# A change to a kernel

A Trainium2 kernel in Tile. Each change is traced through the code before it is run; then its result is given, and at the end why.

## The inputs

From the reference program:

~~~python
D_MODEL = 1024
BATCH = 1
SEQ = 2048
DEPTH = 1
HEAD_DIM = 64
MIX_WIDTH = D_MODEL
FOX_HEADS = (MIX_WIDTH // 2) // HEAD_DIM
SWA_Q_HEADS = (MIX_WIDTH // 2) // HEAD_DIM
SWA_KV_HEADS = 2
SWA_GROUP = SWA_Q_HEADS // SWA_KV_HEADS
WINDOW = 128
Q_BLOCK = 128
ROPE_THETA = 10000.0
RMS_EPS = 1e-6
FOX_W = FOX_HEADS * HEAD_DIM
SWA_W = SWA_Q_HEADS * HEAD_DIM
SWA_KV_W = SWA_KV_HEADS * HEAD_DIM
IN_SIZES = (FOX_W, FOX_W, FOX_W, FOX_HEADS, FOX_W, SWA_W, SWA_KV_W, SWA_KV_W, SWA_W)
IN_WIDTH = FOX_W * 4 + FOX_HEADS + SWA_W * 2 + SWA_KV_W * 2
kernel_name = "hybrid_fox_swa_sink_parallel_heads"
_drawn_inputs = setup_inputs
def setup_inputs(seed: int = 0) -> dict:
    key = jax.random.key(seed)
    ks = jax.random.split(key, 12)
    x = jax.random.normal(ks[0], (BATCH, SEQ, D_MODEL), jnp.float32)
    c = jax.random.normal(ks[1], (BATCH, D_MODEL), jnp.float32)
    positions = jnp.broadcast_to(jnp.arange(SEQ, dtype=jnp.int32)[None, :], (BATCH, SEQ))
    w_ada = jax.random.normal(ks[2], (DEPTH, D_MODEL, 3 * D_MODEL), jnp.float32) * (0.5 * D_MODEL ** -0.5)
    b_ada = jax.random.normal(ks[3], (DEPTH, 3 * D_MODEL), jnp.float32) * 0.02
    g_pre = 1.0 + 0.1 * jax.random.normal(ks[4], (DEPTH, D_MODEL), jnp.float32)
    w_in = jax.random.normal(ks[5], (DEPTH, D_MODEL, IN_WIDTH), jnp.float32) * D_MODEL ** -0.5
    b_fgate = jax.random.uniform(ks[6], (DEPTH, FOX_HEADS), jnp.float32, 1.0, 4.0)
    sinks = jax.random.normal(ks[7], (DEPTH, SWA_Q_HEADS), jnp.float32)
    w_out = jax.random.normal(ks[8], (DEPTH, MIX_WIDTH, D_MODEL), jnp.float32) * MIX_WIDTH ** -0.5
    g_post = 1.0 + 0.1 * jax.random.normal(ks[9], (DEPTH, D_MODEL), jnp.float32)
    return {"x": x, "c": c, "positions": positions, "w_ada": w_ada, "b_ada": b_ada,
            "g_pre": g_pre, "w_in": w_in, "b_fgate": b_fgate, "sinks": sinks,
            "w_out": w_out, "g_post": g_post}
def setup_inputs(seed=0):
    import zlib
    import numpy as np
    out = dict(_drawn_inputs(seed))
    spreads = {}
    factors = {'sinks': 8.0}
    for name, (base, spread) in spreads.items():
        noise = np.random.default_rng([zlib.crc32(name.encode()), seed]).standard_normal(out[name].shape)
        drawn = base * np.exp(spread * noise) if base else spread * noise
        out[name] = __import__('jax').numpy.asarray(drawn.astype(out[name].dtype))
    for name, factor in factors.items():
        out[name] = (out[name] * factor).astype(out[name].dtype)
    return out
~~~

## The kernel

This version passes the check below. Parts that the changes do not touch are left out, as marked.

~~~python
import math
from contextlib import ExitStack
import concourse.bass as bass
import concourse.tile as tile
from concourse import mybir
from concourse.bass_isa import ReduceOp
from concourse.masks import make_identity
from concourse._compat import with_exitstack
F32 = mybir.dt.float32
F32R = mybir.dt.float32r
F16 = mybir.dt.float16
BF16 = mybir.dt.bfloat16
# ... lines 13 to 16 left out
P = 128
S = 2048
D = 1024
KT = D // P
NB = S // P
CH = 512
NCH = S // CH
HALF = 1024
EPS = 1e-6
PS_SCALE = 2.0 ** -25
NEG = -1.0e30
W_AHEAD = 400
EVAC_AHEAD = 1000
ROPE_AHEAD = 300
LIFT = 10.0 * math.log(2.0)
LIFT_A = 3.0 * math.log(2.0)
XA, XB, XC = 2.0 ** 15, 2.0 ** 6, 2.0 ** -5
XM, XR, VW = 66, 69, 129
TWO_PI = 2.0 * math.pi
OFF_QA, OFF_KA, OFF_VA, OFF_FA, OFF_ZA = 0, 512, 1024, 1536, 1544
OFF_QB, OFF_KB, OFF_VB, OFF_ZB = 2056, 2568, 2696, 2824
# ... lines 38 to 54 left out
):
    nc = tc.nc
    V, A, G, PE, SP = nc.vector, nc.scalar, nc.gpsimd, nc.tensor, nc.sync
# ... lines 58 to 60 left out
    PSUM = bass.MemoryType.PSUM
    dram = ctx.enter_context(tc.tile_pool(name="dram", bufs=1, space=DRAM))
    ph1 = ExitStack()
    ps_mm = ph1.enter_context(tc.tile_pool(name="ps_mm", bufs=2, space=PSUM, reuse_waits="tile"))
    ps_s = ph1.enter_context(tc.tile_pool(name="ps_s", bufs=2, space=PSUM, reuse_waits="tile"))
    ps_pv = ph1.enter_context(tc.tile_pool(name="ps_pv", bufs=2, space=PSUM, reuse_waits="tile"))
    const = ctx.enter_context(tc.tile_pool(name="const", bufs=1))
    small = ctx.enter_context(tc.tile_pool(name="small", bufs=4))
    o_d = [dram.tile([CH, D], F32, name=f"o_d{t}") for t in range(NCH)]
    z_d = dram.tile([KT, P, S], F32, name="z_d")
    gg_d = dram.tile([P, D], F32, name="gg_d")
    def sm(n, tag):
        return small.tile([P, n], F32, tag=tag, name=tag)
# ... lines 74 to 77 left out
    def rsqrt_mean(dst, ss, n):
# ... lines 79 to 84 left out
        for it in range(3):
            t = sm(n, "rs_t")
            V.tensor_tensor(t[:], y[:], y[:], op=ALU.mult)
            V.tensor_tensor(t[:], t[:], v[:], op=ALU.mult)
            V.tensor_scalar(t[:], t[:], -0.5, 1.5, op0=ALU.mult, op1=ALU.add)
            y2 = dst if it == 2 else sm(n, "rs_y")
            V.tensor_tensor(y2[:], y[:], t[:], op=ALU.mult)
            y = y2
# ... lines 93 to 100 stand in the diff
    pH = const.tile([P, 1], F32, name="pH")
    Gp = const.tile([P, KT], F32, name="Gp")
    Shp = const.tile([P, KT], F32, name="Shp")
    def load_w(pieces, name, width=P, dst=None, floor=None):
        raw = wpool.tile([P, KT, width], F32, tag=f"wraw{width}", name=f"wr_{name}")
        o = 0
        for col0, n in pieces:
            SP.dma_start(raw[:, :, o:o + n], w_in0[:, col0:col0 + n].rearrange("(k p) n -> p k n", p=P))
            o += n
        with tc.high_priority(offset=W_AHEAD):
# ... lines 111 to 114 left out
            pw = sm(1, "w_pw")
            pow2_floor(pw[:], mx2[:], "w_p2")
            if floor is not None:
                V.tensor_tensor(pw[:], pw[:], floor[:], op=ALU.max)
            sw = sm(1, "w_sw")
            V.reciprocal(sw[:], pw[:])
# ... lines 121 to 127 stand in the diff
    def kappa(pw, name):
        kap = const.tile([P, 1], F32, name=f"kap_{name}")
        V.tensor_scalar(kap[:], pw[:], pH[:], 0.125, op0=ALU.mult, op1=ALU.mult)
        return kap
    ident = const.tile([P, P], F32, name="ident")
    identb = const.tile([P, P], BF16, name="identb")
    identh = const.tile([P, P], F16, name="identh")
    dmaskT = const.tile([P, P], BF16, name="dmaskT")
    lift = const.tile([P, 1], F32, name="lift")
    pfl = const.tile([P, 1], F32, name="pfl")
    csum = const.tile([P, 8, NB], F32, name="csum")
    dmask = const.tile([P, P], BF16, name="dmask")
    bmask = const.tile([P, 2 * P], F32, name="bmask")
    bfg = const.tile([P, 8], F32, name="bfg")
    snk = const.tile([P, 8], F32, name="snk")
    with tc.tile_pool(name="start", bufs=1) as st, tc.tile_pool(name="xin", bufs=7) as xin, \
            tc.tile_pool(name="hst", bufs=3) as hst, tc.tile_pool(name="wad", bufs=2) as wad:
# ... lines 145 to 161 left out
        pt = ps_mm.tile([P, CH], F32, tag="mm", name="pt")
# ... lines 163 to 179 left out
        pm = ps_mm.tile([P, CH], F32, tag="mm", name="pm")
# ... lines 181 to 203 left out
        early = {}
        for ci in range(NCH):
# ... lines 206 to 246 left out
        with tc.high_priority(offset=ROPE_AHEAD):
# ... lines 248 to 301 left out
            pg = ps_mm.tile([P, CH], F32, tag="mm", name="pg")
# ... lines 303 to 318 left out
        pf = ps_mm.tile([P, NB, 2, 8], F32, tag="mm", name="pf")
# ... lines 320 to 337 left out
        pc = ps_mm.tile([P, CH], F32, tag="mm", name="pc")
        PE.matmul(pc[:, 0:P], triu[:], lsf, start=True, stop=True)
        PE.matmul(pc[:, P:2 * P], ones[:], lsf, start=True, stop=True)
        cm = st.tile([P, 2, NB, 8], F32, name="cm")
        V.tensor_copy(cm[:].rearrange("p a t h -> p (a t h)"), pc[:, 0:2 * P])
        tot = st.tile([P, 8], F32, name="tot")
        V.memset(tot[:], 0.0)
# ... lines 345 to 511 stand in the diff
        n = next(n for n in order_ if n not in held)
        order_.remove(n)
        order_.append(n)
# ... lines 515 to 571 stand in the diff
        for col0, n in pieces:
            SP.dma_start(raw[:, :, o:o + n], w_in0[:, col0:col0 + n].rearrange("(k p) n -> p k n", p=P))
            o += n
        wq[key] = [raw]
    def w_max(key):
        mx = sm(1, "w_mx")
        V.tensor_reduce(mx[:], wq[key][0][:], axis=AX.XY, op=ALU.max, apply_absolute_value=True)
# ... lines 579 to 585 stand in the diff
        if floor:
            V.tensor_tensor(pw[:], pw[:], pfl[:], op=ALU.max)
# ... lines 588 to 614 stand in the diff
            if k == 0:
                st_[0] = bank(True)
            whl, ps = wq[key], bk[st_[0]][:]
            for n, (a, b) in enumerate(((0, 0), (0, 1), (1, 0))):
# ... lines 619 to 633 stand in the diff
                SP.dma_start(T[0:64, 2:4, cols_], stg[64:128, :, :])
                SP.dma_start(T[64:128, 1, cols_], stg[0:64, 1, :])
# ... lines 636 to 654 stand in the diff
                cv2 = sm(NB, "a_cv")
                V.scalar_tensor_tensor(cv2[:], lk[:, :, col], -x_, cv[:], op0=ALU.mult, op1=ALU.add)
                cv = cv2
    def key_rows(hd, c_):
        ext_rows(lk[:, 4 * c_:4 * c_ + 4, :], Ts[hd % 2][64:XR, 2, c_ * CH:(c_ + 1) * CH])
    mxt = {}
    def max_units(hd, ci):
        T = Ts[hd % 2]
# ... lines 663 to 689 left out
        us = [lambda u=u, pc=pc: seg(u, pc) for u in range(4) for pc in range(ci + 1)]
        us[-1] = lambda f=us[-1]: (f(), rows())
        return us, ext
    class Step:
        def __init__(self, hd, ci, blocks, first, last):
            self.hd, self.ci, self.first, self.last = hd, ci, first, last
            self.blocks, o = [], 0
            for b in blocks:
                u0 = max(0, b - 4 * ci)
                self.blocks.append((b, u0, o))
                o += CH - u0 * P
            self.w = o
        def scores(self):
            T, ci = Ts[self.hd % 2], self.ci
            self.st = ps_st.tile([P, 2 * CH], F32, tag="st", name="sta")
            for b, u0, o in self.blocks:
                w = CH - u0 * P
                kb_ = slice(b * P, (b + 1) * P)
                qc = slice(ci * CH + u0 * P, (ci + 1) * CH)
                diag = b >= 4 * ci
                PE.matmul(self.st[:, o:o + w], T[:, 3, kb_], T[:, 1, qc], start=True, stop=False)
                PE.matmul(self.st[:, o:o + w], T[0:XR, 2, kb_], T[0:XR, 0, qc], start=False, stop=not diag)
                if diag:
# ... lines 713 to 722 stand in the diff
            hd, ph = self.hd, self.ph
            if self.first:
                self.po_[0] = ps_po.tile([P, 4, 65], F32, tag="po", name="poa")
            po = self.po_[0]
            for n, (b, u0, o) in enumerate(self.blocks):
                for u in range(u0, 4):
                    pq = slice(o + (u - u0) * P, o + (u - u0 + 1) * P)
                    PE.matmul(po[:, u, :], ph[:, 0, pq], vt[:, b, hd, 0:65],
                              start=(self.first and n == 0 and u == 0), stop=False)
                    PE.matmul(po[:, u, 0:64], ph[:, 0, pq], vt[:, b, hd, 65:VW], start=False, stop=False)
                    PE.matmul(po[:, u, :], ph[:, 1, pq], vt[:, b, hd, 0:65], start=False,
                              stop=(self.last and n == len(self.blocks) - 1))
# ... lines 735 to 741 stand in the diff
        po_ = {}
    steps = []
    for hd in range(8):
        for ci in range(NCH):
# ... lines 746 to 764 stand in the diff
            us, ext2 = max_units(hd, ci)
# ... lines 766 to 848 stand in the diff
                steps[s + 1].scores()
            stp_.exp32()
            tick()
            if s:
                steps[s - 1].low()
            for u in todo[:half]:
# ... lines 855 to 874 stand in the diff
        return ctx.enter_context(tc.tile_pool(name=name, bufs=bufs, side=side, reuse_waits="tile"))
    wo = out_pool("wo", 1, "right")
    wor = out_pool("wor", 2, "right")
    oin = out_pool("oin", 2, "left")
# ... lines 879 to 887 left out
    for t in range(NB):
        rows_ = slice(t * P, (t + 1) * P)
# ... lines 890 to 903 left out
        ss = sm(2, "y_ss")
        for n in range(2):
            py = ps_mm.tile([P, CH], F32, tag="mm", name="py")
# ... lines 907 to 921 left out
def kernel(**inputs):
# ... lines 923 to 929 left out
    for name in _INS:
        a = _np.ascontiguousarray(inputs[name])
        arrays[f"in_{name}_dram"] = a
        args.append(nc.dram_tensor(f"in_{name}_dram", a.shape, _mybir.dt.from_np(a.dtype), kind="ExternalInput").ap())
    freq = _np.array([[10000.0 ** (-(j % 32) / 32.0)] for j in range(P)], _np.float32)
    arrays["in_freq_dram"] = freq
    args.append(nc.dram_tensor("in_freq_dram", freq.shape, _mybir.dt.from_np(freq.dtype), kind="ExternalInput").ap())
# ... lines 937 to 943 left out
~~~

## The check

Each version is built for the chip and then run in the instruction-level simulator with its race detector on. The run must end, and the outputs must be finite and agree with the reference within bounds. A version can fail by a data race, a semaphore race, a deadlock, NaN or inf, wrong values, a read of memory that it has not written, or a refusal by the build. The simulator fills memory that was never written with NaN and refuses most reads of bytes that still belong to an earlier tile. Tile gives a tile its slot at its first write; tiles of one tag take their slots in the order in which the code first writes them, while other ready work may be reordered; a deadlock over slots is found when the kernel is built. The race detector takes semaphore waits and drains, with what follows from them, as order. Queue order serves between TensorE's matmuls and transposes, except in the row-tile case below; on another engine it does not order a compute instruction's write after an earlier compute instruction's read, whatever the distance. It also counts as data races, when nothing orders them, two engines on one PSUM bank and 32-partition quadrant, reads included; two matmuls from different row tiles of one tiling mode into one bank and quadrant; and two Pool instructions in which different Q7 cores both read or both write the same 16 partitions, the cores being counted from each operand's start partition. A wait on an engine's compute instruction covers its earlier compute instructions. Most reads of SBUF or PSUM bytes last written under another tensor's name are refused, padding included.

## Change 1, to the kernel above

~~~diff
--- before.py
+++ after.py
@@ -93,8 +93,9 @@
     right = ExitStack()
     hpool = right.enter_context(tc.tile_pool(name="hpool", bufs=1, side="right"))
     wpool = right.enter_context(tc.tile_pool(name="wpool", bufs=2, side="right"))
+    wpq = right.enter_context(tc.tile_pool(name="wpq", bufs=1, side="right"))
     swx = ExitStack()
-    swc = swx.enter_context(tc.tile_pool(name="swc", bufs=1, side="right"))
+    swc = swx.enter_context(tc.tile_pool(name="swc", bufs=1))
     hT = [hpool.tile([P, 2, KT, CH], F16, name=f"hT{i}") for i in range(NCH)]
     cosT = swc.tile([P, S], F32, name="cosT")
     sinT = swc.tile([P, S], F32, name="sinT")
@@ -121,7 +122,7 @@
             V.tensor_scalar(sw[:], sw[:], 2.0 ** 14, None, op0=ALU.mult)
             whl = dst
             if dst is None:
-                whl = wpool.tile([P, 2, KT, width], F16, tag=f"whl{width}", name=f"wh_{name}")
+                whl = (wpq if name == "kb" else wpool).tile([P, 2, KT, width], F16, tag=f"whl{width}", name=f"wh_{name}")
             A.activation(whl[:, 0], raw[:], AF.Identity, scale=sw[:])
             V.scalar_tensor_tensor(whl[:, 1], raw[:], sw[:], whl[:, 0], op0=ALU.mult, op1=ALU.subtract)
         return whl, pw
@@ -345,167 +346,10 @@
         for t in range(NB):
             V.tensor_tensor(csum[:, :, t], cm[:, 0, t, :], tot[:], op=ALU.add)
             V.tensor_tensor(tot[:], tot[:], cm[:, 1, t, :], op=ALU.add)
-    att = ExitStack()
-    swa = ExitStack()
-    def att_pool(name, bufs, stack=att):
-        return stack.enter_context(tc.tile_pool(name=name, bufs=bufs, reuse_waits="tile"))
-    op_ = att_pool("op", 2)
-    stp = att_pool("stp", 3)
-    abp = att_pool("abp", 4, swa)
-    kp = att_pool("kp", 5, swa)
-    vp = att_pool("vp", 3, swa)
-    php = att_pool("php", 4, swa)
-    ptp = att_pool("ptp", 3, swa)
-    def project(whl, evac):
-        for ci in range(NCH):
-            ps = ps_mm.tile([P, CH], F32, tag="mm", name="psmm")
-            for k in range(KT):
-                for n, (a, b) in enumerate(((0, 0), (0, 1), (1, 0))):
-                    PE.matmul(ps[:], whl[:, a, k, :], hT[ci][:, b, k, :],
-                              start=(k == 0 and n == 0), stop=(k == KT - 1 and n == 2))
-            with tc.high_priority(offset=EVAC_AHEAD):
-                evac(ci, ps)
-    def split_psum(ps, hi, lo):
-        A.activation(hi, ps, AF.Copy, scale=PS_SCALE)
-        V.scalar_tensor_tensor(lo, ps, PS_SCALE, hi, op0=ALU.mult, op1=ALU.subtract)
-    def stack_q(stg, dst, r0, o):
-        c_ = slice(o, o + CH)
-        SP.dma_start(dst[0:64, :, c_], stg[r0:r0 + 64, :, :])
-        SP.dma_start(dst[64:128, 0, c_], stg[r0:r0 + 64, 1, :])
-        SP.dma_start(dst[64:128, 1, c_], stg[r0:r0 + 64, 0, :])
-    def stack_k(stg, dst, r0, o):
-        SP.dma_start(dst[0:64, o:o + CH], stg[r0:r0 + 64, 0, :])
-        SP.dma_start(dst[64:128, o:o + CH], stg[r0:r0 + 64, 1, :])
-    def project_v(col0, name):
-        whl, pw = early.pop("vb") if name == "vb" else load_w([(col0, P)], name)
-        kap = kappa(pw, name)
-        tiles = []
-        def evac(ci, ps):
-            stg = stp.tile([P, 2, CH], F16, tag="st", name="stv")
-            split_psum(ps[:], stg[:, 0, :], stg[:, 1, :])
-            if ci % 2 == 0:
-                tiles.append(vp.tile([P, 2, 2, 4, P], F16, tag="v", name="vt"))
-            SP.dma_start_transpose(tiles[-1][:, ci % 2].rearrange("p a b c -> p (a b) c"),
-                                   stg[:].rearrange("p a n -> p (a n)"))
-        project(whl, evac)
-        return tiles, kap
-    def v_block(tiles, kb, hl):
-        return tiles[kb // 8][:, (kb // 4) % 2, hl, kb % 4, :]
-    def project_z(col0, kt, name):
-        whl, pw = load_w([(col0, P)], name)
-        cz = const.tile([P, 1], F32, name=f"cz_{name}")
-        V.tensor_scalar(cz[:], pw[:], pH[:], 2.0 ** -29, op0=ALU.mult, op1=ALU.mult)
-        def evac(ci, ps):
-            t = op_.tile([P, CH], F32, tag="tz", name="tz")
-            A.activation(t[:], ps[:], AF.Tanh, scale=cz[:])
-            V.scalar_tensor_tensor(t[:], t[:], 1.0, ps[:], op0=ALU.add, op1=ALU.mult)
-            SP.dma_start(z_d[kt, :, ci * CH:(ci + 1) * CH], t[:])
-        project(whl, evac)
-        return cz
-    with tc.tile_pool(name="swt", bufs=2, reuse_waits="tile") as swt, \
-            tc.tile_pool(name="sws", bufs=4, reuse_waits="tile") as sws:
-        def rope_evac(ci, ps, stg):
-            cols_ = slice(ci * CH, (ci + 1) * CH)
-            qf = swt.tile([P, CH], F32, tag="qf", name="qf")
-            A.activation(qf[:], ps[:], AF.Copy, scale=PS_SCALE)
-            qs = swt.tile([P, CH], F32, tag="qs", name="qs")
-            for r in range(4):
-                SP.dma_start(qs[32 * r:32 * r + 32, :], qf[32 * (r ^ 1):32 * (r ^ 1) + 32, :])
-            V.tensor_tensor(qf[:], qf[:], cosT[:, cols_], op=ALU.mult)
-            G.tensor_tensor(qs[:], qs[:], sinT[:, cols_], op=ALU.mult)
-            V.tensor_tensor(qf[:], qf[:], qs[:], op=ALU.add)
-            A.activation(stg[:, 0, :], qf[:], AF.Copy)
-            V.tensor_tensor(stg[:, 1, :], qf[:], stg[:, 0, :], op=ALU.subtract)
-        wk, pwk = early.pop("kb")
-        kap_k = kappa(pwk, "kb")
-        kst = [[kp.tile([P, HALF], F16, tag="k", name=f"kb{g}") for g in range(2)] for _ in range(2)]
-        def evac_kb(ci, ps):
-            stg = stp.tile([P, 2, CH], F16, tag="st", name="stk")
-            rope_evac(ci, ps, stg)
-            for g in range(2):
-                stack_k(stg, kst[ci // 2][g], 64 * g, (ci % 2) * CH)
-        project(wk, evac_kb)
-        vtl, kap_v = project_v(OFF_VB, "vb")
-        for j in range(4):
-            g = j // 2
-            wq, pwq = load_w([(OFF_QB + j * P, P)], f"qb{j}")
-            ab = {}
-            def evac_qb(ci, ps):
-                stg = stp.tile([P, 2, CH], F16, tag="st", name="stq")
-                rope_evac(ci, ps, stg)
-                for h in range(2):
-                    if ci % 2 == 0:
-                        ab[h, ci // 2] = abp.tile([P, 2, HALF], F16, tag="ab", name="ab")
-                    stack_q(stg, ab[h, ci // 2], 64 * h, (ci % 2) * CH)
-            project(wq, evac_qb)
-            kap_q = kappa(pwq, f"qb{j}")
-            cz = project_z(OFF_ZB + j * P, 4 + j, f"zb{j}")
-            scl = const.tile([P, 1], F32, name=f"scl_b{j}")
-            V.tensor_scalar(scl[:], kap_q[:], kap_k[:], 0.125, op0=ALU.mult, op1=ALU.mult)
-            fac = const.tile([P, 1], F32, name=f"fac_b{j}")
-            V.tensor_tensor(fac[:], kap_v[:], cz[:], op=ALU.mult)
-            for i in range(NB):
-                k0 = max(i - 1, 0)
-                w = (i + 1 - k0) * P
-                nk = w // P
-                moff = 2 * P - w
-                pss = ps_s.tile([P, 2, 2 * P], F32, tag="s", name="pss")
-                sm_ = sws.tile([P, 2, 2 * P], F32, tag="ss", name="sm_")
-                m = sm(2, "b_m")
-                for h in range(2):
-                    q = ab[h, i // 8]
-                    qo = (i % 8) * P
-                    spans = [(k0, i + 1)] if (k0 // 8 == i // 8) else [(k0, i), (i, i + 1)]
-                    for a_, b_ in spans:
-                        kk = kst[a_ // 8][g][:, (a_ % 8) * P:(a_ % 8) * P + (b_ - a_) * P]
-                        for n in range(2):
-                            PE.matmul(pss[:, h, (a_ - k0) * P:(b_ - k0) * P], q[:, n, qo:qo + P], kk,
-                                      start=(n == 0), stop=(n == 1))
-                    V.tensor_tensor_reduce(sm_[:, h, :w], pss[:, h, :w], bmask[:, moff:], scale=1.0, scalar=-3.0e38,
-                                           op0=ALU.add, op1=ALU.max, accum_out=m[:, h:h + 1])
-                snk2 = snk[:, 2 * j:2 * j + 2]
-                ms = sm(2, "b_ms")
-                V.scalar_tensor_tensor(ms[:], m[:], scl[:], snk2, op0=ALU.mult, op1=ALU.max)
-                nb_ = sm(2, "b_nb")
-                V.tensor_scalar(nb_[:], ms[:], -1.0, LIFT, op0=ALU.mult, op1=ALU.add)
-                es = sm(2, "b_es")
-                V.tensor_tensor(es[:], snk2, nb_[:], op=ALU.add)
-                A.activation(es[:], es[:], AF.Exp)
-                ph = php.tile([P, 2 * HALF], F16, tag="ph", name="phb")
-                rs = sm(2, "b_rs")
-                for h in range(2):
-                    A.activation(ph[:, h * w:(h + 1) * w], sm_[:, h, :w], AF.Exp, scale=scl[:], bias=nb_[:, h:h + 1])
-                    A.activation(sm_[:, h, :w], sm_[:, h, :w], AF.Exp, scale=scl[:], bias=nb_[:, h:h + 1],
-                                 accum_out=rs[:, h:h + 1])
-                V.tensor_tensor(ph[:, 2 * w:4 * w].rearrange("p (h k) -> p h k", h=2), sm_[:, :, :w],
-                                ph[:, 0:2 * w].rearrange("p (h k) -> p h k", h=2), op=ALU.subtract)
-                V.tensor_tensor(rs[:], rs[:], es[:], op=ALU.add)
-                rinv = sm(2, "b_ri")
-                V.reciprocal(rinv[:], rs[:])
-                ptt = ptp.tile([P, 16, P], F16, tag="pt", name="ptb")
-                SP.dma_start_transpose(ptt[:, :4 * nk, :], ph[:, :4 * w])
-                po = ps_pv.tile([P, 2, 64], F32, tag="pv", name="pob")
-                for h in range(2):
-                    for b in range(nk):
-                        for n, (pp_, vv) in enumerate(((0, 0), (0, 1), (1, 0))):
-                            PE.matmul(po[:, h, :], ptt[:, (pp_ * 2 + h) * nk + b, :],
-                                      v_block(vtl, k0 + b, vv)[:, 64 * g:64 * g + 64],
-                                      start=(b == 0 and n == 0), stop=(b == nk - 1 and n == 2))
-                on = op_.tile([P, P], F32, tag="on", name="on")
-                for h in range(2):
-                    V.tensor_scalar(on[:, h * 64:(h + 1) * 64], po[:, h, :], rinv[:, h:h + 1], fac[:],
-                                    op0=ALU.mult, op1=ALU.mult)
-                SP.dma_start(o_d[i // 4][(i % 4) * P:(i % 4 + 1) * P, (4 + j) * P:(5 + j) * P], on[:])
-    swx.close()
-    swa.close()
     ph1.close()
-    fox = ExitStack()
-    def fox_pool(name, bufs, **kw):
-        return fox.enter_context(tc.tile_pool(name=name, bufs=bufs, reuse_waits="tile", **kw))
-    ps_bk = fox_pool("ps_bk", 1, space=PSUM)
-    ps_st = fox_pool("ps_st", 2, space=PSUM)
-    ps_po = fox_pool("ps_po", 1, space=PSUM)
-    fxv = fox_pool("fxv", 1, side="right")
+    bkx = ExitStack()
+    ps_bk = bkx.enter_context(tc.tile_pool(name="ps_bk", bufs=1, space=PSUM, reuse_waits="tile"))
+    fxv = right.enter_context(tc.tile_pool(name="fxv", bufs=1, side="right"))
     bk = [ps_bk.tile([P, CH], F32, name=f"bk{n}") for n in range(3)]
     held, order_ = set(), [0, 1, 2]
     def bank(hold=False):
@@ -515,57 +359,20 @@
         if hold:
             held.add(n)
         return n
+    def release(n):
+        held.discard(n)
+        order_.remove(n)
+        order_.append(n)
     late = []
     def after(n, f):
         late.append([n, f])
     def tick():
-        now = [e for e in late if e[0] <= 1]
+        now = [f for n, f in late if n <= 1]
         late[:] = [[n - 1, f] for n, f in late if n > 1]
-        for _, f in now:
+        for f in now:
             f()
-    vt = fxv.tile([P, NB, 8, VW], F16, name="vt")
-    V.memset(vt[:, :, :, 64:65], 1.0)
-    kap_v = []
-    vx = ExitStack()
-    fxw = vx.enter_context(tc.tile_pool(name="fxw", bufs=1, reuse_waits="tile"))
-    whv = fxw.tile([P, 2, KT, 512], F16, name="whv")
-    def value_units(t):
-        st_ = {}
-        def unit(k):
-            if k == 0:
-                st_[0] = bank(True)
-            ci, o = t // 4, (t % 4) * P
-            for n, (a, b) in enumerate(((0, 0), (1, 0), (0, 1))):
-                PE.matmul(bk[st_[0]][:], hT[ci][:, a, k, o:o + P], whv[:, b, k, :],
-                          start=(k == 0 and n == 0), stop=(k == KT - 1 and n == 2))
-            if k == KT - 1:
-                pv8 = bk[st_[0]][:].rearrange("p (h d) -> p h d", h=8)
-                after(1, lambda: A.activation(vt[:, t, :, 0:64], pv8, AF.Copy, scale=PS_SCALE))
-                def lo():
-                    V.scalar_tensor_tensor(vt[:, t, :, 65:VW], pv8, PS_SCALE, vt[:, t, :, 0:64],
-                                           op0=ALU.mult, op1=ALU.subtract)
-                    held.discard(st_[0])
-                after(2, lo)
-        return [lambda k=k: unit(k) for k in range(KT)]
-    lk = fxv.tile([P, NB, XR], F16, name="lk")
-    V.memset(lk[:], 0.0)
-    V.memset(lk[:, :, 66:67], XA)
-    V.memset(lk[:, :, 67:68], XB)
-    lq = [fxv.tile([P, 4, XR], F16, name=f"lq{n}") for n in range(2)]
-    for n in range(2):
-        V.memset(lq[n][:], 0.0)
-        V.memset(lq[n][:, :, 64:65], XA)
-        V.memset(lq[n][:, :, 65:66], XB)
-        V.memset(lq[n][:, :, 68:69], XC)
-    def ext_rows(src, dst):
-        px = bk[bank()][:]
-        for u in range(4):
-            PE.matmul(px[0:XR, u * P:(u + 1) * P], src[:, u, :], identh[:], start=True, stop=True)
-        after(1, lambda: A.activation(dst, px[64:XR, :], AF.Copy))
-    fxq = fox_pool("fxq", 1, side="right")
-    fxz = fox_pool("fxz", 2, side="right")
-    Ts = [fxq.tile([P, 4, S], F16, name=f"T{n}") for n in range(2)]
     wq = {}
+    floors = {}
     def w_load(key, pieces):
         raw = wpool.tile([P, KT, P], F32, tag="wraw128", name=f"wr_{key}")
         o = 0
@@ -579,7 +386,7 @@
         mx2 = sm(1, "w_mx2")
         G.partition_all_reduce(mx2[:], mx[:], channels=P, reduce_op=ReduceOp.max)
         wq[key].append(mx2)
-    def w_split(key, floor, dst=None):
+    def w_split(key, floor):
         raw, mx2 = wq[key]
         pw = sm(1, "w_pw")
         pow2_floor(pw[:], mx2[:], "w_p2")
@@ -588,27 +395,39 @@
         sw = sm(1, "w_sw")
         V.reciprocal(sw[:], pw[:])
         V.tensor_scalar(sw[:], sw[:], 2.0 ** 14, None, op0=ALU.mult)
-        whl = dst
-        if dst is None:
-            whl = (wpool if floor else fxz).tile([P, 2, KT, P], F16, tag="whl128" if floor else "whlz",
-                                                 name=f"wh_{key}")[:]
+        whl = (wpq if key[0] == "q" else wpool).tile([P, 2, KT, P], F16, tag="whl128", name=f"wh_{key}")
         A.activation(whl[:, 0], raw[:], AF.Identity, scale=sw[:])
         V.scalar_tensor_tensor(whl[:, 1], raw[:], sw[:], whl[:, 0], op0=ALU.mult, op1=ALU.subtract)
         wq[key] = whl
         return pw
-    scl, isc, czs, facs = {}, {}, {}, {}
-    def w_split_qk(hd):
-        kap = kappa(w_split(f"qk{hd}", True), f"qk{hd}")
-        scl[hd] = const.tile([P, 1], F32, name=f"scl_a{hd}")
-        V.tensor_scalar(scl[hd][:], kap[:], kap[:], 0.125, op0=ALU.mult, op1=ALU.mult)
-        isc[hd] = const.tile([P, 1], F32, name=f"isc_a{hd}")
-        V.reciprocal(isc[hd][:], scl[hd][:])
-    def w_split_z(j):
-        pw = w_split(f"za{j}", False)
-        czs[j] = const.tile([P, 1], F32, name=f"cz_za{j}")
-        V.tensor_scalar(czs[j][:], pw[:], pH[:], 2.0 ** -29, op0=ALU.mult, op1=ALU.mult)
-        facs[j] = const.tile([P, 1], F32, name=f"fac_a{j}")
-        V.tensor_tensor(facs[j][:], kap_v[j][:], czs[j][:], op=ALU.mult)
+    scl, isc, czs, facs, kaps = {}, {}, {}, {}, {}
+    def col(name):
+        return const.tile([P, 1], F32, name=name)
+    def w_done(key):
+        kind, j = key[:2], key[2:]
+        pw = w_split(key, kind == "qk")
+        if kind == "qk":
+            kap = kappa(pw, key)
+            scl[key] = col(f"scl_{key}")
+            V.tensor_scalar(scl[key][:], kap[:], kap[:], 0.125, op0=ALU.mult, op1=ALU.mult)
+            isc[key] = col(f"isc_{key}")
+            V.reciprocal(isc[key][:], scl[key][:])
+        elif kind == "qb":
+            kap = kappa(pw, key)
+            scl[key] = col(f"scl_{key}")
+            V.tensor_scalar(scl[key][:], kap[:], kaps["kb"][:], 0.125, op0=ALU.mult, op1=ALU.mult)
+        elif kind == "va":
+            kaps[key] = kappa(pw, key)
+        else:
+            czs[key] = col(f"cz_{key}")
+            V.tensor_scalar(czs[key][:], pw[:], pH[:], 2.0 ** -29, op0=ALU.mult, op1=ALU.mult)
+            facs[key] = col(f"fac_{key}")
+            V.tensor_tensor(facs[key][:], kaps["vb" if kind == "zb" else f"va{j}"][:], czs[key][:], op=ALU.mult)
+    def pieces(key):
+        kind, j = key[:2], int(key[2:])
+        if kind == "qk":
+            return [(OFF_QA + j * 64, 64), (OFF_KA + j * 64, 64)]
+        return [({"qb": OFF_QB, "va": OFF_VA, "za": OFF_ZA, "zb": OFF_ZB}[kind] + j * P, P)]
     def proj_units(key, ci, evac):
         st_ = {}
         def unit(k):
@@ -619,15 +438,223 @@
                 PE.matmul(ps, whl[:, a, k, :], hT[ci][:, b, k, :],
                           start=(k == 0 and n == 0), stop=(k == KT - 1 and n == 2))
             if k == KT - 1:
-                evac(ps, lambda: held.discard(st_[0]))
+                evac(ps, lambda: release(st_[0]))
         return [lambda k=k: unit(k) for k in range(KT)]
+    def value_units(key, ci, hi, lo):
+        st_ = {}
+        def unit(n_):
+            if n_ == 0:
+                st_[0] = bank(True)
+            whl, ps = wq[key], bk[st_[0]][:]
+            u = n_ // 2
+            for k in range(4 * (n_ % 2), 4 * (n_ % 2) + 4):
+                for n, (a, b) in enumerate(((0, 0), (1, 0), (0, 1))):
+                    PE.matmul(ps[:, u * P:(u + 1) * P], hT[ci][:, a, k, u * P:(u + 1) * P], whl[:, b, k, :],
+                              start=(k == 0 and n == 0), stop=(k == KT - 1 and n == 2))
+            if n_ == 7:
+                pv4 = ps.rearrange("p (t h d) -> p t h d", t=4, h=2)
+                after(1, lambda: A.activation(hi, pv4, AF.Copy, scale=PS_SCALE))
+                def low():
+                    for h in range(2):
+                        V.scalar_tensor_tensor(lo[:, :, h], pv4[:, :, h], PS_SCALE, hi[:, :, h],
+                                               op0=ALU.mult, op1=ALU.subtract)
+                    release(st_[0])
+                after(2, low)
+        return [lambda n=n: unit(n) for n in range(8)]
+    def evac_z(kt, key, ci):
+        def evac(ps, free):
+            t = op_.tile([P, CH], F32, tag="tz", name="tz")
+            def mul():
+                V.scalar_tensor_tensor(t[:], t[:], 1.0, ps, op0=ALU.add, op1=ALU.mult)
+                free()
+                SP.dma_start(z_d[kt, :, ci * CH:(ci + 1) * CH], t[:])
+            after(1, lambda: A.activation(t[:], ps, AF.Tanh, scale=czs[key][:]))
+            after(2, mul)
+        return evac
+    vt = fxv.tile([P, NB, 8, VW], F16, name="vt")
+    lk = fxv.tile([P, NB, XR], F16, name="lk")
+    lq = [fxv.tile([P, 4, XR], F16, name=f"lq{n}") for n in range(2)]
+    for eng_, ap, val in ((V, vt[:, :, :, 64:65], 1.0), (V, lk[:], 0.0), (V, lk[:, :, 66:67], XA),
+                          (V, lk[:, :, 67:68], XB)):
+        eng_.memset(ap, val)
+    for n in range(2):
+        V.memset(lq[n][:], 0.0)
+        V.memset(lq[n][:, :, 64:65], XA)
+        V.memset(lq[n][:, :, 65:66], XB)
+        V.memset(lq[n][:, :, 68:69], XC)
+    def va_units(j, ci):
+        rows_ = slice(4 * ci, 4 * ci + 4)
+        heads = slice(2 * j, 2 * j + 2)
+        return value_units(f"va{j}", ci, vt[:, rows_, heads, 0:64], vt[:, rows_, heads, 65:VW])
+    swa = ExitStack()
+    def swa_pool(name, bufs, **kw):
+        return swa.enter_context(tc.tile_pool(name=name, bufs=bufs, reuse_waits="tile", **kw))
+    op_ = swa_pool("op", 2)
+    stp = swa_pool("stp", 2)
+    abp = swa_pool("abp", 6)
+    kvp = swa_pool("kvp", 1)
+    swt = swa_pool("swt", 1)
+    sws = swa_pool("sws", 2)
+    php = swa_pool("php", 3)
+    ptp = swa_pool("ptp", 3)
+    ps_s = swa_pool("ps_s", 3, space=PSUM)
+    ps_pv = swa_pool("ps_pv", 2, space=PSUM)
+    kst = [kvp.tile([P, S], F16, name=f"kst{g}") for g in range(2)]
+    vb = kvp.tile([P, NB, 2, P], F16, name="vb")
+    for key in ("kb", "vb"):
+        wq[key], pw = early.pop(key)
+        kaps[key] = kappa(pw, key)
+    def evac_rope(ci, finish):
+        cols_ = slice(ci * CH, (ci + 1) * CH)
+        def evac(ps, free):
+            qf = swt.tile([P, CH], F32, tag="qf", name="qf")
+            qs = swt.tile([P, CH], F32, tag="qs", name="qs")
+            stg = stp.tile([P, 2, CH], F16, tag="st", name="stb")
+            def copy():
+                A.activation(qf[:], ps, AF.Copy, scale=PS_SCALE)
+                free()
+                for r in range(4):
+                    SP.dma_start(qs[32 * r:32 * r + 32, :], qf[32 * (r ^ 1):32 * (r ^ 1) + 32, :])
+            def turn():
+                V.tensor_tensor(qf[:], qf[:], cosT[:, cols_], op=ALU.mult)
+                G.tensor_tensor(qs[:], qs[:], sinT[:, cols_], op=ALU.mult)
+            def low():
+                V.tensor_tensor(stg[:, 1, :], qf[:], stg[:, 0, :], op=ALU.subtract)
+                finish(stg)
+            after(1, copy)
+            after(3, turn)
+            after(4, lambda: V.tensor_tensor(qf[:], qf[:], qs[:], op=ALU.add))
+            after(5, lambda: A.activation(stg[:, 0, :], qf[:], AF.Copy))
+            after(6, low)
+        return evac
+    def kb_units(ci):
+        cols_ = slice(ci * CH, (ci + 1) * CH)
+        def finish(stg):
+            for g in range(2):
+                SP.dma_start(kst[g][0:64, cols_], stg[64 * g:64 * g + 64, 0, :])
+                SP.dma_start(kst[g][64:128, cols_], stg[64 * g:64 * g + 64, 1, :])
+        return proj_units("kb", ci, evac_rope(ci, finish))
+    def vb_units(ci):
+        rows_ = slice(4 * ci, 4 * ci + 4)
+        return value_units("vb", ci, vb[:, rows_, :, 0:64], vb[:, rows_, :, 64:128])
+    ab = {}
+    def qb_units(j, ci):
+        def finish(stg):
+            for h in range(2):
+                q = ab[j, ci, h] = abp.tile([P, 2, CH], F16, tag="ab", name="ab")
+                r = slice(64 * h, 64 * h + 64)
+                SP.dma_start(q[0:64, :, :], stg[r, :, :])
+                SP.dma_start(q[64:128, 0, :], stg[r, 1, :])
+                SP.dma_start(q[64:128, 1, :], stg[r, 0, :])
+        return proj_units(f"qb{j}", ci, evac_rope(ci, finish))
+    class Window:
+        def __init__(self, j, i):
+            self.j, self.i, self.g = j, i, j // 2
+            self.k0 = max(i - 1, 0)
+            self.w = (i + 1 - self.k0) * P
+            self.nk = self.w // P
+        def scores(self):
+            w, i = self.w, self.i
+            self.pss = ps_s.tile([P, 2, 2 * P], F32, tag="s", name="pss")
+            for h in range(2):
+                q = ab[self.j, i // 4, h]
+                qo = (i % 4) * P
+                for n in range(2):
+                    PE.matmul(self.pss[:, h, :w], q[:, n, qo:qo + P], kst[self.g][:, self.k0 * P:(i + 1) * P],
+                              start=(n == 0), stop=(n == 1))
+        def maxima(self):
+            w, moff = self.w, 2 * P - self.w
+            key = f"qb{self.j}"
+            self.sm_ = sws.tile([P, 2, 2 * P], F32, tag="ss", name="sm_")
+            m = sm(2, "b_m")
+            for h in range(2):
+                V.tensor_tensor_reduce(self.sm_[:, h, :w], self.pss[:, h, :w], bmask[:, moff:], scale=1.0,
+                                       scalar=-3.0e38, op0=ALU.add, op1=ALU.max, accum_out=m[:, h:h + 1])
+            snk2 = snk[:, 2 * self.j:2 * self.j + 2]
+            ms = sm(2, "b_ms")
+            V.scalar_tensor_tensor(ms[:], m[:], scl[key][:], snk2, op0=ALU.mult, op1=ALU.max)
+            self.nb = sm(2, "b_nb")
+            V.tensor_scalar(self.nb[:], ms[:], -1.0, LIFT, op0=ALU.mult, op1=ALU.add)
+            self.es = sm(2, "b_es")
+            V.tensor_tensor(self.es[:], snk2, self.nb[:], op=ALU.add)
+        def exps(self):
+            w, key, nb_ = self.w, f"qb{self.j}", self.nb
+            self.ph = php.tile([P, 8 * P], F16, tag="ph", name="phb")
+            self.rs = sm(2, "b_rs")
+            A.activation(self.es[:], self.es[:], AF.Exp)
+            for h in range(2):
+                A.activation(self.ph[:, h * w:(h + 1) * w], self.sm_[:, h, :w], AF.Exp, scale=scl[key][:],
+                             bias=nb_[:, h:h + 1])
+                A.activation(self.sm_[:, h, :w], self.sm_[:, h, :w], AF.Exp, scale=scl[key][:],
+                             bias=nb_[:, h:h + 1], accum_out=self.rs[:, h:h + 1])
+        def low(self):
+            w = self.w
+            V.tensor_tensor(self.ph[:, 2 * w:4 * w].rearrange("p (h k) -> p h k", h=2), self.sm_[:, :, :w],
+                            self.ph[:, 0:2 * w].rearrange("p (h k) -> p h k", h=2), op=ALU.subtract)
+            V.tensor_tensor(self.rs[:], self.rs[:], self.es[:], op=ALU.add)
+            self.rinv = sm(2, "b_ri")
+            V.reciprocal(self.rinv[:], self.rs[:])
+            self.ptt = ptp.tile([P, 8, P], F16, tag="pt", name="ptb")
+            SP.dma_start_transpose(self.ptt[:, :4 * self.nk, :], self.ph[:, :4 * w])
+        def pv(self):
+            nk, j, i = self.nk, self.j, self.i
+            po = ps_pv.tile([P, 2, 64], F32, tag="pv", name="pob")
+            for h in range(2):
+                for b in range(nk):
+                    for n, (pp_, vv) in enumerate(((0, 0), (0, 1), (1, 0))):
+                        PE.matmul(po[:, h, :], self.ptt[:, (pp_ * 2 + h) * nk + b, :],
+                                  vb[:, self.k0 + b, self.g, 64 * vv:64 * vv + 64],
+                                  start=(b == 0 and n == 0), stop=(b == nk - 1 and n == 2))
+            def out_():
+                on = op_.tile([P, P], F32, tag="on", name="on")
+                for h in range(2):
+                    V.tensor_scalar(on[:, h * 64:(h + 1) * 64], po[:, h, :], self.rinv[:, h:h + 1],
+                                    facs[f"zb{j}"][:], op0=ALU.mult, op1=ALU.mult)
+                SP.dma_start(o_d[i // 4][(i % 4) * P:(i % 4 + 1) * P, (4 + j) * P:(5 + j) * P], on[:])
+            after(1, out_)
+    pkeys, punits = [], []
+    def add(key, us):
+        if key not in pkeys and key not in ("kb", "vb"):
+            at = len(punits) - (24 if key[:2] == "za" else 0)
+            events.setdefault(max(at - 26, 0), []).append(lambda: w_load(key, pieces(key)))
+            events.setdefault(max(at - 16, 1), []).append(lambda: w_max(key))
+            events.setdefault(max(at - 8, 2), []).append(lambda: w_done(key))
+        if key not in pkeys:
+            pkeys.append(key)
+        punits.extend(us)
+    events = {}
+    others = []
+    for kind, j in (("zb", 0), ("zb", 1), ("va", 0), ("zb", 2), ("zb", 3), ("va", 1), ("va", 2)):
+        key = f"{kind}{j}"
+        others += [(key, va_units(j, ci) if kind == "va" else proj_units(key, ci, evac_z(4 + j, key, ci)))
+                   for ci in range(NCH)]
+    for ci in range(NCH):
+        add("kb", kb_units(ci))
+        add("vb", vb_units(ci))
+    for ci in range(3):
+        add("qb0", qb_units(0, ci))
+        add(*others[ci])
+    N_PRO = len(punits)
+    qbs = [(f"qb{c_ // 4}", qb_units(c_ // 4, c_ % 4)) for c_ in range(3, 16)]
+    n_o = 3
+    for n, (key, us) in enumerate(qbs):
+        add(key, us)
+        lim = 3 + 3 * (n + 1) // 2 if n + 1 < len(qbs) else len(others)
+        for key2, us2 in others[n_o:lim]:
+            add(key2, us2)
+        n_o = lim
+    N_SWA = len(punits)
+    for ci in range(NCH):
+        add("va3", va_units(3, ci))
+    N_V3 = len(punits)
     def evac_qk(hd, ci):
-        T, cols_ = Ts[hd % 2], slice(ci * CH, (ci + 1) * CH)
-        def evac(ps, release):
+        cols_ = slice(ci * CH, (ci + 1) * CH)
+        def evac(ps, free):
+            T = Ts[hd % 2]
             stg = stp.tile([P, 2, CH], F16, tag="st", name="stq")
             def lo():
                 V.scalar_tensor_tensor(stg[:, 1, :], ps, PS_SCALE, stg[:, 0, :], op0=ALU.mult, op1=ALU.subtract)
-                release()
+                free()
                 for n in range(2):
                     SP.dma_start(T[0:64, n, cols_], stg[0:64, 0, :])
                 SP.dma_start(T[64:128, 3, cols_], stg[64:128, 0, :])
@@ -636,19 +663,90 @@
             after(1, lambda: A.activation(stg[:, 0, :], ps, AF.Copy, scale=PS_SCALE))
             after(2, lo)
         return evac
-    def evac_z(j, ci):
-        def evac(ps, release):
-            t = op_.tile([P, CH], F32, tag="tz", name="tz")
-            def mul():
-                V.scalar_tensor_tensor(t[:], t[:], 1.0, ps, op0=ALU.add, op1=ALU.mult)
-                release()
-                SP.dma_start(z_d[j, :, ci * CH:(ci + 1) * CH], t[:])
-            after(1, lambda: A.activation(t[:], ps, AF.Tanh, scale=czs[j][:]))
-            after(2, mul)
-        return evac
+    def qk_units(hd, ci):
+        return proj_units(f"qk{hd}", ci, evac_qk(hd, ci))
+    def za_units(hd, n):
+        j, ci = hd // 2, 2 * (hd % 2) + n
+        return proj_units(f"za{j}", ci, evac_z(j, f"za{j}", ci))
+    for ci in range(NCH):
+        add("qk0", qk_units(0, ci))
+    N_QK0 = len(punits)
+    for hd in range(1, 9):
+        for part in range(6):
+            if part in (3, 5):
+                add(f"za{(hd - 1) // 2}", za_units(hd - 1, (part - 3) // 2))
+            elif hd < 8:
+                add(f"qk{hd}", qk_units(hd, (0, 1, 2, 0, 3)[part]))
+    windows = [Window(j, i) for j in range(4) for i in range(NB)]
+    pos = [0]
+    def fill(n, each=None):
+        for _ in range(n):
+            for f in events.pop(pos[0], []):
+                f()
+            punits[pos[0]]()
+            pos[0] += 1
+            if each:
+                each()
+    cnt = [0]
+    def tick2():
+        cnt[0] += 1
+        if cnt[0] % 2 == 0:
+            tick()
+    swa_order = tc.manual_schedule()
+    with swa_order:
+        fill(N_PRO, tick2)
+        for _ in range(4):
+            tick()
+        base = pos[0]
+        NW = len(windows)
+        windows[0].scores()
+        after(1, windows[0].maxima)
+        for n, wd in enumerate(windows):
+            goal = base + (N_SWA - base) * (n + 1) // NW
+            todo = goal - pos[0]
+            if n + 1 < NW:
+                windows[n + 1].scores()
+            if n:
+                windows[n - 1].low()
+            tick()
+            wd.exps()
+            fill(todo // 2)
+            if n >= 2:
+                windows[n - 2].pv()
+            tick()
+            fill(todo - todo // 2)
+            if n + 1 < NW:
+                windows[n + 1].maxima()
+        windows[NW - 1].low()
+        tick()
+        fill(8)
+        windows[NW - 2].pv()
+        tick()
+        fill(8)
+        windows[NW - 1].pv()
+        tick()
+        tick()
+    swa.close()
+    swx.close()
+    fox = ExitStack()
+    def fox_pool(name, bufs, **kw):
+        return fox.enter_context(tc.tile_pool(name=name, bufs=bufs, reuse_waits="tile", **kw))
+    ps_st = fox_pool("ps_st", 2, space=PSUM)
+    ps_po = fox_pool("ps_po", 1, space=PSUM)
+    op_ = fox_pool("opa", 2)
+    stp = fox_pool("stpa", 3)
+    fxq = fox_pool("fxq", 1, side="right")
+    fxp = fox_pool("fxp", 2, side="right")
+    fxh = fox_pool("fxh", 4, side="right")
+    def ext_rows(src, dst):
+        px = bk[bank()][:]
+        for u in range(4):
+            PE.matmul(px[0:XR, u * P:(u + 1) * P], src[:, u, :], identh[:], start=True, stop=True)
+        after(1, lambda: A.activation(dst, px[64:XR, :], AF.Copy))
+    Ts = [fxq.tile([P, 4, S], F16, name=f"T{n}") for n in range(2)]
     def key_limbs(hd):
         cv = sm(NB, "a_cv")
-        V.tensor_scalar(cv[:], csum[:, hd, :], isc[hd][:], None, op0=ALU.mult)
+        V.tensor_scalar(cv[:], csum[:, hd, :], isc[f"qk{hd}"][:], None, op0=ALU.mult)
         for col, x_, nx in ((64, XA, True), (65, XB, True), (68, XC, False)):
             V.tensor_scalar(lk[:, :, col], cv[:], 1.0 / x_, None, op0=ALU.mult)
             if nx:
@@ -713,10 +811,10 @@
                     PE.matmul(self.st[:, o:o + P], identb[:], dmaskT[:], start=False, stop=True)
         def exp32(self):
             self.p32 = fxp.tile([P, 2 * CH], F32, tag="p32", name="p32")
-            A.activation(self.p32[:, :self.w], self.st[:, :self.w], AF.Exp, scale=scl[self.hd][:], bias=lift[:])
+            A.activation(self.p32[:, :self.w], self.st[:, :self.w], AF.Exp, scale=scl[f"qk{self.hd}"][:], bias=lift[:])
         def exp16(self):
             self.ph = fxh.tile([P, 2, 2 * CH], F16, tag="ph", name="pha")
-            A.activation(self.ph[:, 0, :self.w], self.st[:, :self.w], AF.Exp, scale=scl[self.hd][:], bias=lift[:])
+            A.activation(self.ph[:, 0, :self.w], self.st[:, :self.w], AF.Exp, scale=scl[f"qk{self.hd}"][:], bias=lift[:])
         def low(self):
             V.tensor_tensor(self.ph[:, 1, :self.w], self.p32[:, :self.w], self.ph[:, 0, :self.w], op=ALU.subtract)
         def pv(self):
@@ -735,7 +833,7 @@
             if self.last:
                 rinv = sm(4, "a_ri")
                 V.reciprocal(rinv[:], po[:, :, 64])
-                V.tensor_scalar(rinv[:], rinv[:], facs[hd // 2][:], None, op0=ALU.mult)
+                V.tensor_scalar(rinv[:], rinv[:], facs[f"za{hd // 2}"][:], None, op0=ALU.mult)
                 on = op_.tile([P, 4, 64], F32, tag="ona", name="ona")
                 V.tensor_tensor(on[:], po[:, :, 0:64], rinv[:].unsqueeze(2).broadcast_to([P, 4, 64]), op=ALU.mult)
                 SP.dma_start(o_d[self.ci][:, hd * 64:(hd + 1) * 64].rearrange("(u p) d -> p u d", p=P), on[:])
@@ -746,19 +844,6 @@
             bl = [[b, b + 1] for b in range(0, 4 * ci + 4, 2)]
             steps += [Step(hd, ci, b, n == 0, n == len(bl) - 1) for n, b in enumerate(bl)]
     NS = len(steps) // 8
-    pj = []
-    for hd in range(8):
-        qk = [proj_units(f"qk{hd}", ci, evac_qk(hd, ci)) for ci in range(NCH)]
-        j, zc0 = hd // 2, 2 * (hd % 2)
-        z = [proj_units(f"za{j}", ci, evac_z(j, ci)) for ci in (zc0, zc0 + 1)]
-        pj.append((qk, z))
-    punits = [u for c_ in pj[0][0] for u in c_]
-    n_pro = len(punits)
-    for hd in range(1, 9):
-        qk = pj[hd][0] if hd < 8 else [[], [], [], []]
-        z = pj[hd - 1][1]
-        for c_ in (qk[0], qk[1], qk[2], z[0], qk[3], z[1]):
-            punits += c_
     munits, ext = [], None
     for hd in range(8):
         for ci in range(NCH):
@@ -766,83 +851,49 @@
             munits += us[:2] + ([ext] if ext else []) + us[2:]
             ext = ext2
     munits.append(ext)
-    M_HEAD = 44
-    def qk_pieces(hd):
-        return [(OFF_QA + hd * 64, 64), (OFF_KA + hd * 64, 64)]
+    M_HEAD, M_LEAD, PV_LAG = 44, 26, 2
     with tc.manual_schedule():
-        w_load("qk0", qk_pieces(0))
-        w_max("qk0")
-        w_split_qk(0)
-        key_limbs(0)
-        for j in range(4):
-            w_load(f"va{j}", [(OFF_VA + j * P, P)])
-            w_max(f"va{j}")
-            kap_v.append(kappa(w_split(f"va{j}", False, whv[:, :, :, j * P:(j + 1) * P]), f"va{j}"))
-        w_load("za0", [(OFF_ZA, P)])
-        w_max("za0")
-        w_split_z(0)
-        w_load("qk1", qk_pieces(1))
-        w_max("qk1")
-        w_split_qk(1)
+        mi = 0
         for n in range(2):
             for c_ in range(NCH):
                 ext_rows(lq[0], Ts[n][64:XR, 0, c_ * CH:(c_ + 1) * CH])
                 tick()
+        fill(N_V3 - pos[0], tick2)
+        fill(8, tick2)
+        key_limbs(0)
         for c_ in range(NCH):
             key_rows(0, c_)
             tick()
-        for pi in range(n_pro):
-            punits[pi]()
-            tick()
-        pi, mi = n_pro, 0
-        M_LEAD = 26
-        vunits = [u for t in range(NB) for u in value_units(t)]
-        for n, u in enumerate(vunits):
-            u()
-            if n >= 12 and n % 3 == 0 and mi < M_LEAD:
+        while pos[0] < N_QK0 or mi < M_LEAD:
+            if pos[0] < N_QK0:
+                fill(1)
+            if mi < M_LEAD and pos[0] >= N_QK0 - 20:
                 munits[mi]()
                 mi += 1
-            tick()
-        assert mi == M_LEAD
+            tick2()
         for _ in range(3):
             tick()
-        vx.close()
-        fxp = fox_pool("fxp", 2, side="right")
-        fxh = fox_pool("fxh", 3, side="right")
         steps[0].scores()
-        p_tot = len(punits) - n_pro
+        p0, p_tot = pos[0], len(punits) - pos[0]
         w_all = sum(s.w for s in steps)
         w_acc = 0
         for s, stp_ in enumerate(steps):
             hd, r = divmod(s, NS)
             w_acc += stp_.w
-            p_goal = n_pro + min(p_tot, int(round(48 * 8 * w_acc / w_all)))
+            npn = p0 + min(p_tot, 48 * 8 * w_acc // w_all) - pos[0]
             m_goal = min(len(munits), M_LEAD + int(round((s + 1) * M_HEAD / NS)))
             todo = []
-            npn, nmn = p_goal - pi, m_goal - mi
+            nmn = m_goal - mi
             a = b = 0
             while a < npn or b < nmn:
                 if b >= nmn or (a < npn and a * nmn <= b * npn):
-                    todo.append(punits[pi + a])
+                    todo.append(lambda: fill(1))
                     a += 1
                 else:
                     todo.append(munits[mi + b])
                     b += 1
-            pi, mi = p_goal, m_goal
+            mi = m_goal
             half = (len(todo) + 1) // 2
-            j = (hd + 1) // 2
-            if r == 2 and hd + 2 < 8:
-                w_load(f"qk{hd + 2}", qk_pieces(hd + 2))
-            if r == 4 and hd % 2 == 1 and hd < 7:
-                w_load(f"za{j}", [(OFF_ZA + j * P, P)])
-            if r == 12 and hd % 2 == 1 and hd < 7:
-                w_max(f"za{j}")
-            if r == 14 and hd % 2 == 1 and hd < 7:
-                w_split_z(j)
-            if r == 13 and hd + 2 < 8:
-                w_max(f"qk{hd + 2}")
-            if r == 16 and hd + 2 < 8:
-                w_split_qk(hd + 2)
             if r == 2 and hd + 1 < 8:
                 key_limbs(hd + 1)
             if s + 1 < len(steps):
@@ -855,20 +906,21 @@
                 u()
             stp_.exp16()
             tick()
-            if s:
-                steps[s - 1].pv()
+            if s >= PV_LAG:
+                steps[s - PV_LAG].pv()
             for u in todo[half:]:
                 u()
             if 3 <= r < 7 and hd + 1 < 8:
                 key_rows(hd + 1, r - 3)
-        assert pi == len(punits) and mi == len(munits)
+        assert pos[0] == len(punits) and mi == len(munits) and not events
         tick()
         tick()
         steps[-1].low()
-        steps[-1].pv()
+        for n in range(PV_LAG, 0, -1):
+            steps[-n].pv()
     fox.close()
+    bkx.close()
     right.close()
-    att.close()
     ps_mm = ctx.enter_context(tc.tile_pool(name="ps_y", bufs=2, space=PSUM, reuse_waits="tile"))
     ps_s = ctx.enter_context(tc.tile_pool(name="ps_o", bufs=2, space=PSUM, reuse_waits="tile"))
     def out_pool(name, bufs, side):
~~~

### Trace

1. Hunks in order.
- Pools: new `wpq`, bufs=1, right side. `swc` moves to the left side.
- `load_w`: the `kb` whl tile goes to `wpq`.
- The old SWA block is removed. `ph1` closes earlier, and `bk` (3 banks) now opens before SWA.
- `release` rotates `order_`. `now` holds only functions at fire time.
- `w_split`: keys with `key[0] == "q"` go to `wpq` (tag `whl128`), all others to `wpool` (bufs=2).
- `w_done`, `pieces` and `value_units` are new, as are the `evac_*` functions. `Window` uses 3 `ps_s` banks and 2 `ps_pv` banks.
- `add` puts weight events at `at-26`, `at-16` and `at-8`. `fill` runs the events and units.
- Two manual schedules follow. Fox has `fxh` at 4 and `PV_LAG` 2.

2. PSUM. SWA uses bk 3 + s 3 + pv 2 = 8 banks; `[P,2,256]` F32 is 2 KiB, one bank. Fox uses bk 3 + 2 tiles of 4 KiB (4 banks) + po 1 = 8. Both fit.

3. Pool nesting. On the left, `swc` opens first and the `swa` pools later; `swa.close()` precedes `swx.close()`. On the right the order is hpool, wpool, wpq, fxv, then the fox pools, with fox closed before `right`. The nesting is last in, first out.

4. SBUF in SWA. hT 64 KiB, vt 32.25, cos and sin 16, wraw 8, whl 8+4, kst 8, vb 8, ab 12, op 5, stp 4, qf and qs 4, ss 4, ph 6, pt 6, limbs about 3: roughly 192 KiB. Fox: hT 64, vt 32.25, raw and whl 20, Ts 32, p32 8, ph 16, op 6, stp 6, limbs about 3: roughly 188 KiB. Against about 208 KiB usable, small and const tiles decide the rest, and their full list is partly left out. Nothing printed overflows.

5. Can `bank()` run out? In SWA a projection holds one bank for 8 units and frees it one or two ticks later. The main loop runs 304/64 = 4.75 units per two ticks, so at most two banks are held. One remains.

6. `ab` slots: six, so three row chunks of two heads. Chunk n+3 reuses chunk n, whose last read is in `windows[4n+3].scores()`, at iteration 4n+2. For n=0, the unit at offset 7 runs in the second half of iteration 1, and `low` fires six ticks later, in iteration 4, against a last read in iteration 2. For n=3, offset 63 runs in iteration 13 and its `low` fires in iteration 16, against 14. For n=12, offset 247 runs near iteration 52, before window 60 is scored at 59. Both reuse and readiness hold.

7. `qf` and `qs` have one slot. The closest `qb` projections end 16 units apart. For offsets 47 and 63, the first `low` fires at iteration 13's first tick and the next `copy` at iteration 14. For 87 and 103 it is iteration 21's second tick, then iteration 22's first. The slot is free in code order.

8. Raw weights: `wraw128` has two slots and each is live from `at-26` to `at-8`. The tightest trio is qk0 (starting 336 past N_PRO), qk1 (368) and za0 (first unit at 392, shifted by 24, hence 368). qk0 is split at 328; qk1 and za0 load at 342. Only two are live.

9. Now `wpq`, a single slot: `whl = (wpq if key[0] == "q" else wpool).tile(...)`. Each new tile's first write, at `at-8`, must come after the last matmul that reads the previous one. The readers are the units, through `wq[key]`.
- kb: units end at 56, qb0 starts at 64, and its split is at 56. Events run before the unit at that position, so unit 55 is already issued. Fine.
- qb0 to qb1, relative to N_PRO: qb0 ends at 8; qb1 starts at 16, split at 8. Fine.
- qb1 to qb2: ends at 88, starts at 96, split at 88. Fine.
- qb2 to qb3: ends at 168, starts at 176, split at 168. Fine.
- qb3 to qk0: qb3 ends at 248, qk0 is split at 328. Fine.

10. Does the same 8-unit gap exist from qk0 to qk1? `for ci in range(NCH): add("qk0", ...)` fills 336 to 367, so N_QK0 = 368. The next `add`, for hd=1 and part=0, is `add("qk1", qk_units(1, 0))` with `at = len(punits)` = 368. No other projection lies between. Its `w_done` is filed at 360. qk0's chunk 3 occupies 360 to 367 and still reads `wq["qk0"]`.

11. Run position 360: `fill(1)` pops the event before `punits[360]()`. `w_split("qk1")` issues `A.activation(whl[:, 0], raw[:], ...)`, the first write of a second `whl128` tile in the one-slot pool. The slot belongs to qk0's tile until 8 units × 3 matmuls issued afterwards have read it. The write waits for matmuls that come later in the code.

12. Could PE run ahead so that ScalarE merely stalls? Both calls sit inside `tc.manual_schedule()`, and ScalarE is strict FIFO. From position 348 each trip also issues one of `munits`. By 360 twelve have run, which is chunk 0's 4 segments and 8 of chunk 1's. The next ones are chunk 2's first two segments and then chunk 1's ext unit. Later ScalarE work, including the PSUM evacuations issued by `after(1, ...)` and `tick2`, queues behind the blocked activation. The interleaved PE work needs those evacuations: `ext_rows` takes a bank from `bk`, ScalarE copies it out, and only three banks exist with one held by the projection. PE would stop before unit 367, closing the cycle. The body of `seg` is left out, so its exact bank use is unseen, but the slot request before the remaining readers is printed.

13. Later heads: the order is qk ci 0, 1, 2, za, qk ci 3, za. Eight za units separate one head's end from the next head's start, so the split falls exactly at the end (qk1 ends at 408, qk2 starts at 416, split at 408). The one-slot design relies on this gap, and only the first head lacks it.

14. `wpool` whl tiles: zb0 after vb, and va3 (304 to 335) with za0 split at 360, stay within two slots.

15. Weighing: space, banks, `ab` and rope temporaries close. The one-slot `wpq` is asked for qk1's weights at 360 while qk0's units 360 to 367 are still to be issued, on every run and with no dependence on timing. The forecast is a deadlock over that slot, which the build should find.

Verdict before the run: it deadlocks (chance of passing: 7 in 100).

### Result

The version deadlocked.

~~~text
DeadlockException: Deadlock detected!
Tile wh_qk1_7907 (needed by I-7908, InstActivation from kernel.py::399) is waiting for a slot of tag 'whl128' of pool 'wpq' (bufs=1); all of that tag's slots are held by wh_qk0_7608.
If the tiles on a line above must be live at the same time, raise bufs= for their tag or give some of them another tag.
  line 992, in kernel: with _tile.TileContext(nc) as tc:
~~~

## Trying a fix

Steps 9 to 11 found it: wh_qk1_7907 is the tile that w_done files at 360, I-7908 its first A.activation, and wh_qk0_7608 the holder of wpq's single whl128 slot. Only this w_done must move, to 368, after qk0's last unit; no SBUF is added.

~~~diff
--- before.py
+++ after.py
@@ -619,5 +619,6 @@
             events.setdefault(max(at - 26, 0), []).append(lambda: w_load(key, pieces(key)))
             events.setdefault(max(at - 16, 1), []).append(lambda: w_max(key))
-            events.setdefault(max(at - 8, 2), []).append(lambda: w_done(key))
+            ahead = 0 if key == "qk1" else 8
+            events.setdefault(max(at - ahead, 2), []).append(lambda: w_done(key))
         if key not in pkeys:
             pkeys.append(key)
~~~

At 368 every qk0 matmul is issued, and fill runs w_done before unit 368 reads wq. Step 0 has two units to fill, so isc exists before key_limbs(1) at r 2. The raw tile stays until 368; with za0 that is two slots, and qk2 loads at 390. Later heads keep their eight-unit gap, and space is unchanged. The remaining risk is a space overflow, race or ordering fault hidden behind this deadlock. Chance of passing: 77 in 100.

The patched version read memory that it had not written, or went out of bounds.

~~~text
RuntimeError: Attempt to read data for sbuf tensor T0_7455 (id: 1069) accessed memory that's potentially conflicting with
  - vb_1210 (line 503, id: 213)
~~~

### A second try, on top of the first

The deadlock is gone; a second fault that it hid shows. T0's slot overlaps vb's old bytes, and T0_7455 is read before a write. Counting as the trace does, munits[0] runs after unit 347 and munits[4], chunk 1's first segment, after unit 351, chunk 1's last. That unit only queues the T0 writes: the even-trip tick2 makes lo run two trips later. munits[13] likewise precedes chunk 2's lo. Segments likely read their chunk's queries, as seg is left out. The change's N_QK0 - 20 sets this off. Each segment has to follow its chunk's lo. Starting four trips later puts munits[4] in trip 12 and munits[13] in trip 21. A tick per trip also makes lo run one trip after the projection, and ext_rows' copy before another unit takes its bank.

~~~diff
--- before.py
+++ after.py
@@ -869,8 +869,8 @@
             if pos[0] < N_QK0:
                 fill(1)
-            if mi < M_LEAD and pos[0] >= N_QK0 - 20:
+            if mi < M_LEAD and pos[0] >= N_QK0 - 16:
                 munits[mi]()
                 mi += 1
-            tick2()
+            tick()
         for _ in range(3):
             tick()
~~~

With ticks each trip, chunk 1's lo runs in trip 9 and chunk 2's in trip 17, ahead of trips 12 and 21. Chunk 3 is written before munits[26] in step 0. Two banks are held only in trips 9 and 17, so one stays free. Head 1's chunks keep a lead of several units. No space is added. The risk is in the left-out seg and rows, or another fault not yet reached. Chance of passing: 77 in 100.

The patched version passed the check.

The pass bears out both order faults. The build for the check succeeds and the simulated run ends with right values; the patched version was not run on a chip. The patch cures them. It gives up `qk1`'s eight-unit preparation lead and starts the maximum units four trips later. That segments read their chunk's queries was a guess at the left-out `seg`. Neither line of the second try was tested alone. By the printed counts the later start by itself puts the `lo` of chunks 1 and 2 before their first segments. Whether the banks also needed the change from `tick2()` to `tick()` turns on the left-out `seg` and `rows`.

## Why change 1 failed

The rule for the deadlock comes from the code: in a one-slot tag, a tile's first write must not stand ahead of the old tile's last reader in the code if that reader depends on work queued behind the write, because under `tc.manual_schedule()` nothing later on the same engine can move ahead of it. Before the change, `whl128` tiles came from `wpool` with `bufs=2`, so the old tile and the new one could be live together.

The runs showed a second fault. Work filed with `after` takes its place in the code only when a tick fires it, so a reader must be issued after that tick, not merely after the unit that files it. `evac_qk` files the copy into `stg` and then `lo`, whose DMAs write `T`. At one tick for every two units, the first segments of chunks 1 and 2 were issued before their `lo`. Tile takes dependencies from code order, so such a read does not wait for the write. Before the change, all of `qk0`'s units, with a tick after each, and at least 12 value units came before `munits[0]`.

On a chip. The build stops while the instructions are being ordered, so no program exists and nothing reaches a chip.

The trace in hindsight. The forecast was right. Steps 9 to 11 decided it and hold: one slot, `qk1` starting at 368 and split at 360, eight `qk0` units still unissued, all counted from `N_PRO`.

Step 12 is false in "By 360 twelve have run, which is chunk 0's 4 segments and 8 of chunk 1's". The test follows `fill(1)`, so pos values 348 to 360 give 13 `munits`: chunk 0's 4 segments, its `ext`, and 8 of chunk 1's. Its longer cycle through banks and evacuations leaned on the left-out body of `seg`, and the message does not show it.

The same step listed which `munits` run by that position but did not compare them with the ticks that fire `lo`. That comparison would have shown the second fault, which the first try's forecast left open only in general terms.

Step 1 also calls `value_units` and the `evac_*` functions new: `value_units`, `evac_z` and `evac_qk` stood in the earlier kernel and were rewritten or adjusted, which does not affect the forecast.

The space totals of step 4 rested partly on left-out tiles; the patched version adds no tile and passes. Step 13 holds: later heads have eight `za` units between them.

To carry over. When weight tiles share a one-slot pool and are prepared a fixed number of units ahead, compare for every consecutive pair of keys the new tile's first write with the old tile's last reading unit, above all where one phase's unit order hands over to the next. Where writes are deferred by ticks, count the ticks as well as the units before the first reader.
